# A change to a kernel

A Trainium2 kernel in raw Bass. Each change is traced through the code before it is run; then its result is given, and at the end why.

## The inputs

From the reference program:

~~~python
D_MODEL = 1024
BATCH = 1
SEQ = 1024
DEPTH = 1
DEC_BATCH = 1
DEC_SEQ = 64
PAST_LEN = 2048
CHUNK = 64
SB_HEADS = 16
SB_HEAD_DIM = 64
SB_WIDTH = SB_HEADS * SB_HEAD_DIM
SB_BLOCK = 128
GM_GROUPS = 8
GM_GROUP_DIM = 128
GM_WIDTH = GM_GROUPS * GM_GROUP_DIM
GM_CHUNK = 128
D_FF = 2816
CONV_WIDTH = 3
EPS = 1e-6
IN_WIDTH = 2 * GM_WIDTH + 3 * SB_WIDTH
kernel_name = "hybrid_stream_gmlp_stickbreak_convffn"
_drawn_inputs = setup_inputs
def setup_inputs(seed: int = 0) -> dict:
    key = jax.random.key(seed)
    ks = jax.random.split(key, 32)
    f32 = jnp.float32
    def nrm(k, shape, scale):
        return jax.random.normal(k, shape, f32) * scale
    def gain(k, shape):
        return 1.0 + 0.02 * jax.random.normal(k, shape, f32)
    L = DEPTH
    return {
        "x_prompt": nrm(ks[0], (BATCH, SEQ, D_MODEL), 1.0),
        "x_sample": nrm(ks[1], (DEC_BATCH, DEC_SEQ, D_MODEL), 1.0),
        "cache_sb_k": nrm(ks[2], (L, DEC_BATCH, PAST_LEN, SB_HEADS, SB_HEAD_DIM), 1.0),
        "cache_sb_v": nrm(ks[3], (L, DEC_BATCH, PAST_LEN, SB_HEADS, SB_HEAD_DIM), 1.0),
        "state_ffn_conv": nrm(ks[4], (L, DEC_BATCH, CONV_WIDTH - 1, 2 * D_FF), 1.0),
        "g_pre_mix": gain(ks[5], (L, D_MODEL)),
        "w_in": nrm(ks[6], (L, D_MODEL, IN_WIDTH), D_MODEL ** -0.5),
        "ln_v_g": gain(ks[7], (L, GM_WIDTH)),
        "ln_v_b": nrm(ks[8], (L, GM_WIDTH), 0.02),
        "w_s": nrm(ks[9], (L, GM_GROUPS, GM_CHUNK, GM_CHUNK), 0.5 * GM_CHUNK ** -0.5),
        "b_s": gain(ks[10], (L, GM_GROUPS, GM_CHUNK)),
        "w_gate": nrm(ks[11], (L, D_MODEL, 2 * D_MODEL), D_MODEL ** -0.5),
        "b_gate": nrm(ks[12], (L, 2 * D_MODEL), 0.01),
        "w_branch_a": nrm(ks[13], (L, GM_WIDTH, D_MODEL), GM_WIDTH ** -0.5),
        "w_branch_b": nrm(ks[14], (L, SB_WIDTH, D_MODEL), SB_WIDTH ** -0.5),
        "w_o": nrm(ks[15], (L, D_MODEL, D_MODEL), D_MODEL ** -0.5),
        "g_post_mix": gain(ks[16], (L, D_MODEL)),
        "g_pre_ffn": gain(ks[17], (L, D_MODEL)),
        "w_up": nrm(ks[18], (L, D_MODEL, 2 * D_FF), D_MODEL ** -0.5),
        "w_conv": nrm(ks[19], (L, CONV_WIDTH, 2 * D_FF), CONV_WIDTH ** -0.5),
        "b_conv": nrm(ks[20], (L, 2 * D_FF), 0.02),
        "w_down": nrm(ks[21], (L, D_FF, D_MODEL), D_FF ** -0.5),
        "g_post_ffn": gain(ks[22], (L, D_MODEL)),
    }
def setup_inputs(seed=0):
    import zlib
    import numpy as np
    out = dict(_drawn_inputs(seed))
    spreads = {}
    factors = {'ln_v_g': 22.955,
     'ln_v_b': 24.162,
     'b_s': 5.163,
     'b_gate': 8.0,
     'g_post_mix': 3.481,
     'g_pre_ffn': 2.776,
     'b_conv': 3.462,
     'g_post_ffn': 49.63,
     'cache_sb_k': 3.872}
    for name, (base, spread) in spreads.items():
        noise = np.random.default_rng([zlib.crc32(name.encode()), seed]).standard_normal(out[name].shape)
        drawn = base * np.exp(spread * noise) if base else spread * noise
        out[name] = __import__('jax').numpy.asarray(drawn.astype(out[name].dtype))
    for name, factor in factors.items():
        out[name] = (out[name] * factor).astype(out[name].dtype)
    return out
~~~

## The kernel

This version passes the check below. Parts that the changes do not touch are left out, as marked.

~~~python
import itertools
from contextlib import ExitStack
import concourse.bass as bass
from concourse import mybir
from concourse.alu_op_type import AluOpType as ALU
ACT = mybir.ActivationFunctionType
F32 = mybir.dt.float32
F32R = mybir.dt.float32r
I32 = mybir.dt.int32
P = 128
D = 1024
KT = D // P
SEQ, DEC, PAST = 1024, 64, 2048
# ... lines 14 to 16 left out
FF = 2816
FT = FF // P
GAP = 2
COLS = GAP + SEQ + GAP + DEC
NCH = 3
CH = COLS // NCH
SCOL = GAP + SEQ + GAP
TILES = SEQ // P + 1
SLOT = 1024
FFN_SLOTS = 6
EPS = 1e-6
SCALE = DH ** -0.5
RSQRT_MAGIC = float(0x5F3759DF)
def rows(m):
    return P if m < TILES - 1 else DEC
def col(m):
    return GAP + m * P if m < TILES - 1 else SCOL
class Place:
    def __init__(self, nc, start, size):
        self.nc, self.at, self.end = nc, start, start + size
# ... lines 37 to 55 left out
class Chain:
    def __init__(self, eng, sem, start=0):
        self.eng, self.sem, self.n = eng, sem, start
    def step(self, ins):
        self.n += 1
        ins.then_inc(self.sem, 1)
        self.eng.wait_ge(self.sem, self.n)
class Weights:
# ... lines 64 to 71 left out
        self.raw, self.hi, self.lo = buffers
# ... lines 73 to 90 left out
    def ready(self, pe, n):
        pe.wait_ge(self.split, n * 2 + (self.CREDIT + 2))
def hold(eng, passed):
    eng.sem_inc(passed)
def three_passes(nc, out, stat_hi, stat_lo, mov_hi, mov_lo, first, last):
    nc.tensor.matmul(out, stat_hi, mov_lo, start=first, stop=False)
    nc.tensor.matmul(out, stat_hi, mov_hi, start=False, stop=False)
    return nc.tensor.matmul(out, stat_lo, mov_hi, start=False, stop=last)
def rsqrt_steps(nc, chain, v, y, t, scale):
    vec = nc.vector
    chain.step(vec.tensor_scalar(v, v, scale, EPS, ALU.mult, ALU.add))
    chain.step(vec.tensor_scalar(t.bitcast(I32), v.bitcast(I32), 1, None, ALU.logical_shift_right))
    chain.step(vec.tensor_scalar(y.bitcast(I32), t.bitcast(I32), -1.0, RSQRT_MAGIC, ALU.mult, ALU.add))
    for _ in range(3):
        chain.step(vec.scalar_tensor_tensor(out=t, in0=y, scalar=-0.5, in1=y, op0=ALU.mult, op1=ALU.mult))
        chain.step(vec.tensor_tensor(t, t, v, ALU.mult))
        chain.step(vec.scalar_tensor_tensor(out=y, in0=t, scalar=1.5, in1=y, op0=ALU.add, op1=ALU.mult))
# ... lines 108 to 110 left out
        last = eng.memset(a[:, :, GAP + SEQ:SCOL].bitcast(F32), 0.0)
    return last
PAR = {"b_gate": 0, "b_s": 16, "b_conv": 24, "w_conv0": 128, "w_conv1": 172, "w_conv2": 256,
       "state0": 384, "state1": 428}
MASKED = -1.0e30
class Scratch:
    def __init__(self, nc):
        def dram(name, shape):
            return nc.dram_tensor(name, shape, F32, kind="Internal").ap()
# ... lines 120 to 127 left out
        self.x2 = dram("x2_scratch", (SEQ + DEC, D))
def build_layer(nc, a, o):
# ... lines 130 to 137 left out
    par = small("par", [P, 512])
# ... lines 139 to 154 left out
def feature_part(nc, out, ring, slot, pair, chunk, first=0, count=3 * KT):
    c = slice(chunk * CH, (chunk + 1) * CH)
    for at in range(first, first + count):
# ... lines 158 to 161 left out
        last = nc.tensor.matmul(out[:, 0:CH], stat[:, slot, w], mov[:, k, c], start=(at == 0), stop=(at == 3 * KT - 1))
    return last
def phase_project(nc, a, o, d, ident, par, hT, start, size):
# ... lines 165 to 168 left out
    SLOTS = 3
    WIDE = TILES * P
# ... lines 171 to 177 left out
        return sum(1 for kind in KINDS[:n] if kind in "VKB")
    def splits_before(n):
        return sum(1 for kind in KINDS[:n] if kind in "QKB")
# ... lines 181 to 186 left out
    with ExitStack() as ctx:
        s = Sems(nc, ctx, "p1")
        f = Place(nc, start, size)
        ring = Weights(nc, s, Weights.buffers("p1", SLOTS, f, f))
# ... lines 191 to 194 left out
        hi = [f("p1_hi0", [P, WIDE]), f("p1_hi1", [P, WIDE])]
        lo = [f("p1_lo0", [P, WIDE]), f("p1_lo1", [P, WIDE])]
        tok = [f("p1_tok0", [P, WIDE]), f("p1_tok1", [P, WIDE])]
        par_rows = f("par_rows", [P, 4, P])
        g_row = f("g_pre_row", [P, D])
        lng = f("ln_g_row", [P, D])
        lnb = f("ln_b_row", [P, D])
        junk = f("p1_squares", [P, D])
# ... lines 203 to 205 left out
        ss = f("ss", [P, TILES])
        rstd = f("rstd", [P, TILES])
        tmp = f("rs_tmp", [P, TILES])
# ... lines 209 to 217 left out
        def tiles(buf):
            return buf[:].rearrange("p (m c) -> p m c", c=P)
        with nc.Block() as block:
            @block.sync
            def _(sp):
# ... lines 223 to 283 left out
            def _(pool):
# ... lines 285 to 313 left out
            def _(pe):
# ... lines 315 to 379 left out
            def _(act):
                def square(m):
                    act.wait_ge(s(f"x_ready{m}"), 16)
                    nc.scalar.activation(junk[0:rows(m), :], x_tok[0:rows(m), m, :], ACT.Square,
                                         accum_out=ss[0:rows(m), m:m + 1]).then_inc(s("squares"), 1)
                    act.wait_ge(s("squares"), m + 1)
# ... lines 386 to 401 left out
                def round_off(n):
                    b, kind = n % 2, KINDS[n]
                    if kind == "B":
                        act.wait_ge(s("taken"), 3 * turns_before(n) + 3)
                        src, size = tok[turns_before(n) % 2], WIDE
                    else:
                        act.wait_ge(s("line"), ENDS[n])
                        src, size = line[b], COLS
                    if hi_units(n):
                        act.wait_ge(s(f"hi_stored{b}"), 16 * hi_units(n))
                    if KINDS[n - 2] in "QKB":
                        act.wait_ge(s("lo"), splits_before(n - 2) + 1)
                    nc.scalar.activation(hi[b][:, 0:size].bitcast(F32R), src[:, 0:size], ACT.Copy).then_inc(s("hi"), 1)
                def take(n):
                    t, j = turns_before(n), n % KT
                    for b in range(3):
                        act.wait_ge(s("turned"), 3 * t + b + 1)
                        m0, m1, r = 4 * b, min(4 * b + 4, TILES), rows(4 * b)
                        src = psA[0:r, b, 0:(m1 - m0) * P].rearrange("p (m c) -> p m c", c=P)
                        if KINDS[n] == "V":
                            nc.scalar.activation(v_tok[0:r, m0:m1, j * P:(j + 1) * P], src, ACT.Gelu_apprx_tanh).then_inc(s("taken"), 1)
                            continue
                        if b == 0 and tok_units(t):
                            act.wait_ge(s(f"tok_stored{t % 2}"), 16 * tok_units(t))
                        if b == 0 and KINDS[n - 2] == "B":
                            act.wait_ge(s("lo"), splits_before(n - 2) + 1)
                        nc.scalar.activation(tiles(tok[t % 2])[0:r, m0:m1, :], src, ACT.Copy).then_inc(s("taken"), 1)
# ... lines 429 to 465 left out
            def _(dve):
                ch = Chain(dve, s("dve_chain"))
# ... lines 468 to 511 left out
                for g in range(GROUPS):
# ... lines 513 to 517 left out
                    for t in range(3):
# ... lines 519 to 524 left out
                        bias = bs[:, g, 0:size].unsqueeze(1).to_broadcast([P, count, size])
# ... lines 526 to 529 left out
def phase_prompt_attention(nc, a, d, ident, par, hT, start, size):
# ... lines 531 to 564 left out
    with ExitStack() as ctx:
        s = Sems(nc, ctx, "p4")
        f = Place(nc, start, size)
        ring = Weights(nc, s, Weights.buffers("p4", 2, f, f))
# ... lines 569 to 583 left out
        psD = ctx.enter_context(nc.psum_tensor("p4_psD", [P, 3, 512], F32))
        psY = ctx.enter_context(nc.psum_tensor("p4_psY", [P, 512], F32))
        with nc.Block() as block:
            @block.sync
            def _(sp):
# ... lines 589 to 648 left out
            def _(pool):
# ... lines 650 to 680 left out
            def _(pe):
# ... lines 682 to 759 left out
            def _(act):
# ... lines 761 to 779 left out
                def gate(e):
                    n, c = e // NCH, e % NCH
                    bias = PAR["b_gate"] + (n % 2) * KT + n // 2
# ... lines 783 to 785 left out
                    nc.scalar.activation(gates[:, e % GST, :], psD[:, e % 3, 0:CH], ACT.Sigmoid,
                                         bias=par[:, bias:bias + 1]).then_inc(s("gate"), 1)
# ... lines 788 to 804 left out
            def _(dve):
# ... lines 806 to 833 left out
def phase_sample_attention(nc, a, d, ident, yaT, start, size):
# ... lines 835 to 859 left out
    with ExitStack() as ctx:
        s = Sems(nc, ctx, "p5")
        f = Place(nc, start, size)
        ring = Weights(nc, s, Weights.buffers("p5", 2, f, f))
# ... lines 864 to 883 left out
        psD = ctx.enter_context(nc.psum_tensor("p5_psD", [P, 2, 512], F32))
        psY = ctx.enter_context(nc.psum_tensor("p5_psY", [P, 512], F32))
        halves = (slice(0, DH), slice(DH, P))
        with nc.Block() as block:
            @block.sync
            def _(sp):
# ... lines 890 to 968 left out
            def _(pool):
# ... lines 970 to 1001 left out
            def _(pe):
# ... lines 1003 to 1073 left out
            def _(act):
# ... lines 1075 to 1116 left out
            def _(dve):
# ... lines 1118 to 1183 left out
def phase_merge(nc, a, d, ybT, mgT, rf, rf_size):
    w_b = a["w_branch_b"][0].rearrange("(k p) c -> p k c", p=P)
    SLOTS = 3
    BANKS = 6
# ... lines 1188 to 1192 left out
    with ExitStack() as ctx:
        s = Sems(nc, ctx, "p6")
        f = Place(nc, rf, rf_size)
        ring = Weights(nc, s, Weights.buffers("p6", SLOTS, f, f))
# ... lines 1197 to 1200 left out
        with nc.Block() as block:
            @block.sync
            def _(sp):
# ... lines 1204 to 1224 left out
            def _(pool):
# ... lines 1226 to 1231 left out
            def _(pe):
# ... lines 1233 to 1242 left out
            def _(act):
# ... lines 1244 to 1252 left out
                ready = [0, 0, 0]
# ... lines 1254 to 1265 left out
            def _(dve):
                clear_gaps(nc, nc.vector, *ybT).then_inc(s("gaps"), 1)
                for i, (c, h) in enumerate(LOADS):
                    dve.wait_ge(s("yb_hi"), i + 1)
                    for c0, c1 in SPANS[c]:
                        last = nc.vector.tensor_tensor(ybT[1][:, h * HK:(h + 1) * HK, c0:c1], stage[:, i % 3, :, c0 - c * CH:c1 - c * CH],
                                                       ybT[0][:, h * HK:(h + 1) * HK, c0:c1].bitcast(F32), ALU.subtract)
                    last.then_inc(s("yb_lo"), 1)
                def lo(q):
                    n, c = ORDER[q]
                    dve.wait_ge(s("merged_hi"), q + 1)
                    nc.vector.tensor_tensor(mgT[1][:, n, c * CH:(c + 1) * CH], ta[:, q % BANKS, :],
                                            mgT[0][:, n, c * CH:(c + 1) * CH].bitcast(F32), ALU.subtract).then_inc(s("merged_lo"), 1)
                for q in range(len(ORDER)):
# ... lines 1280 to 1282 left out
                    nc.vector.tensor_tensor(gb[:, b, :], ps[:, b, 0:CH], gb[:, b, :], ALU.mult).then_inc(s("gated"), 1)
                    dve.wait_ge(s("gated"), q + 1)
                    dve.wait_ge(s(f"ta_ready{b}"), 16 * use)
                    nc.vector.tensor_tensor(ta[:, b, :], ta[:, b, :], gb[:, b, :], ALU.add).then_inc(s("merged"), 1)
# ... lines 1287 to 1289 left out
def phase_output(nc, a, ident, mgT, x2_dram, ffn_ring, r0, r0_size, rf, rf_size):
# ... lines 1291 to 1295 left out
    with ExitStack() as ctx:
# ... lines 1297 to 1310 left out
        h2 = f("p7_h2", [P, 2, D])
        junk = f("p7_squares", [P, D])
        own_raw = g("p7_w_raw", [P, RAW - 2, SLOT])
        w_raw = [next_raw[:, 0, :], next_raw[:, 1, :], own_raw[:, 0, :], own_raw[:, 1, :]]
        ss = f("p7_ss", [P, 2, 2])
        rstd = f("p7_rstd", [P, 2, 2])
        tmp = f("p7_tmp", [P, 2, 2])
        ps = ctx.enter_context(nc.psum_tensor("p7_ps", [P, 2, D], F32))
        psT = ctx.enter_context(nc.psum_tensor("p7_psT", [P, 2, KT, P], F32))
        with nc.Block() as block:
            @block.sync
            def _(sp):
# ... lines 1323 to 1332 left out
                sp.dma_start(g_post[:], a["g_post_mix"].to_broadcast([P, D])).then_inc(s("g_ready"), 16)
                sp.dma_start(g_ffn[:], a["g_pre_ffn"].to_broadcast([P, D])).then_inc(s("g_ready"), 16)
                for m in range(TILES):
                    if m >= 2:
                        sp.wait_ge(s("x2_ready"), m - 1)
                    src = a["x_prompt"][0, m * P:(m + 1) * P, :] if m < TILES - 1 else a["x_sample"][0]
                    sp.dma_start(x[0:rows(m), m % 2, :], src).then_inc(s(f"x_ready{m % 2}"), 16)
            @block.gpsimd
            def _(pool):
                for n in range(AHEAD):
                    pool.wait_ge(s(f"next_ready{n}"), 16)
                    nc.gpsimd.tensor_scalar(next_hi[:, n, :], next_raw[:, n, :], 1.0, 0.0, ALU.mult, ALU.add).then_inc(s("next_split"), 1)
                    pool.wait_ge(s("next_split"), 2 * n + 1)
                    nc.gpsimd.tensor_tensor(next_lo[:, n, :], next_raw[:, n, :], next_hi[:, n, :].bitcast(F32),
                                            ALU.subtract).then_inc(s("next_split"), 1)
                for m in range(TILES):
                    pool.wait_ge(s("x2_ready"), m + 1)
                    pool.dma_start(x2_dram[m * P:m * P + rows(m), :], y[0:rows(m), m % 2, :]).then_inc(s(f"x2_stored{m % 2}"), 16)
# ... lines 1351 to 1353 left out
            def _(pe):
                def product(m):
                    for c in range(2):
                        if m >= 2 and c == 0:
                            pe.wait_ge(s("y_scaled"), m - 1)
                        for k in range(KT):
# ... lines 1360 to 1362 left out
                            last = three_passes(
                                nc, ps[0:rows(m), m % 2, c * 512:(c + 1) * 512], mgT[0][:, k, col(m):col(m) + rows(m)],
                                mgT[1][:, k, col(m):col(m) + rows(m)], w_hi[:, slot, at:at + 512],
                                w_lo[:, slot, at:at + 512], k == 0, k == KT - 1)
                    last.then_inc(s("product"), 1)
                def turn(m):
# ... lines 1369 to 1371 left out
                    for k in range(KT):
                        last = nc.tensor.transpose(psT[:, m % 2, k, 0:rows(m)], h2[0:rows(m), m % 2, k * P:(k + 1) * P],
                                                   ident[0:rows(m), 0:rows(m)])
                    last.then_inc(s("h2_turned"), 1)
                product(0)
                product(1)
                for m in range(TILES):
                    if m + 2 < TILES:
                        product(m + 2)
                    turn(m)
            @block.scalar
            def _(act):
                def hi(m):
                    act.wait_ge(s("h2_turned"), m + 1)
                    nc.scalar.activation(h2T[0][:, :, col(m):col(m) + rows(m)], psT[:, m % 2, :, 0:rows(m)],
                                         ACT.Copy).then_inc(s("h2T_hi"), 1)
                for n in range(8):
                    act.wait_ge(s(f"raw_ready{n % RAW}"), 16 * (n // RAW + 1))
                    nc.scalar.activation(w_hi[:, n, :], w_raw[n % RAW], ACT.Copy).then_inc(s("w_hi"), 1)
                act.wait_ge(s("ss_set"), 1)
                for m in range(TILES):
                    r = rows(m)
                    act.wait_ge(s("product"), m + 1)
                    if m >= 2:
                        act.wait_ge(s("h2_ready"), m - 1)
                    nc.scalar.activation(junk[0:r, :], ps[0:r, m % 2, :], ACT.Square,
                                         accum_out=ss[0:r, m % 2, 0:1]).then_inc(s("squares"), 1)
                    act.wait_ge(s("squares"), 2 * m + 1)
                    if m >= LAG:
                        hi(m - LAG)
                    act.wait_ge(s("x2_ready"), m + 1)
                    nc.scalar.activation(junk[0:r, :], y[0:r, m % 2, :], ACT.Square,
                                         accum_out=ss[0:r, m % 2, 1:2]).then_inc(s("squares"), 1)
                    act.wait_ge(s("squares"), 2 * m + 2)
                for m in range(TILES - LAG, TILES):
                    hi(m)
            @block.vector
            def _(dve):
                for n in range(8):
                    dve.wait_ge(s("w_hi"), n + 1)
                    nc.vector.tensor_tensor(w_lo[:, n, :], w_raw[n % RAW], w_hi[:, n, :].bitcast(F32),
                                            ALU.subtract).then_inc(s("w_lo"), 1)
                ch = Chain(dve, s("dve_chain"))
                nc.vector.memset(ss[:], 1.0).then_inc(s("ss_set"), 1)
                ch.step(clear_gaps(nc, nc.vector, *h2T))
                dve.wait_ge(s("g_ready"), 32)
                def lo(m):
                    c = slice(col(m), col(m) + rows(m))
                    dve.wait_ge(s("h2T_hi"), m + 1)
                    nc.vector.tensor_tensor(h2T[1][:, :, c], psT[:, m % 2, :, 0:rows(m)], h2T[0][:, :, c].bitcast(F32),
                                            ALU.subtract).then_inc(s("h2T_lo"), 1)
                for m in range(TILES):
                    r, b = rows(m), m % 2
                    dve.wait_ge(s("squares"), 2 * m + 1)
                    rsqrt_steps(nc, ch, ss[0:r, b, 0:1], rstd[0:r, b, 0:1], tmp[0:r, b, 0:1], 1.0 / D)
                    if m >= 2:
                        dve.wait_ge(s(f"x2_stored{b}"), 16 * (m // 2))
                    nc.vector.scalar_tensor_tensor(out=y[0:r, b, :], in0=ps[0:r, b, :], scalar=rstd[0:r, b, 0:1],
                                                   in1=g_post[0:r, :], op0=ALU.mult, op1=ALU.mult).then_inc(s("y_scaled"), 1)
                    dve.wait_ge(s("y_scaled"), m + 1)
                    dve.wait_ge(s(f"x_ready{b}"), 16 * (m // 2 + 1))
                    nc.vector.tensor_tensor(y[0:r, b, :], y[0:r, b, :], x[0:r, b, :], ALU.add).then_inc(s("x2_ready"), 1)
                    if m >= LAG:
                        lo(m - LAG)
                    dve.wait_ge(s("squares"), 2 * m + 2)
                    rsqrt_steps(nc, ch, ss[0:r, b, 1:2], rstd[0:r, b, 1:2], tmp[0:r, b, 1:2], 1.0 / D)
                    if m >= 2:
                        dve.wait_ge(s("h2_turned"), m - 1)
                    nc.vector.scalar_tensor_tensor(out=h2[0:r, b, :], in0=y[0:r, b, :], scalar=rstd[0:r, b, 1:2],
                                                   in1=g_ffn[0:r, :], op0=ALU.mult, op1=ALU.mult).then_inc(s("h2_ready"), 1)
                for m in range(TILES - LAG, TILES):
                    lo(m)
def phase_ffn(nc, a, o, ident, par, h2T, x2_dram, ffn_ring, ffn_ring_end, r0, r0_size, rf, rf_size):
    w_up = a["w_up"][0].rearrange("(k p) c -> p k c", p=P)
    w_down = a["w_down"][0].rearrange("(f p) c -> f p c", p=P)
    SHARES = 2 * TILES
    CHUNKS = 2 * NCH
# ... lines 1449 to 1455 stand in the diff
        r_ = Place(nc, r0, r0_size)
        ring = Weights(nc, s, ffn_ring)
        acc = r_("p8_acc", [P, TILES, D])
        hid_hi = r_("p8_hid_hi", [P, COLS], F32R)
# ... lines 1460 to 1470 stand in the diff
        junk = nc.alloc_sbuf_tensor_at("p8_squares", [P, D], F32, offset=r1 + (TILES + 1) * D * 4)
# ... lines 1472 to 1477 stand in the diff
            return (b * SHARES + n) % BANKS
# ... lines 1479 to 1488 stand in the diff
                def step(f, b, first):
                    for kind in range(AHEAD if first else 0, 3):
                        src = (w_up[:, :, bass.ds(f * P + kind * FF, P)] if kind < 2
# ... lines 1492 to 1507 stand in the diff
            @block.gpsimd
            def _(pool):
                def step(f, b, first):
                    for kind in range(AHEAD if first else 0, 3):
                        if kind < 2:
                            pool.wait_ge(s("up"), f * CHUNKS + (kind + 1) * NCH)
                        else:
                            pool.wait_ge(s("share"), f * SHARES + SHARES)
# ... lines 1516 to 1531 stand in the diff
                    ring.ready(pe, f * 3 + kind)
                    slot = 3 * b + kind
                    for c in range(NCH):
                        pe.wait_ge(s("up_taken"), f * CHUNKS + (kind * NCH + c + 1))
                        cols = slice(c * CH, (c + 1) * CH)
                        for k in range(KT):
                            w = slice(k * P, (k + 1) * P)
                            last = three_passes(nc, psU[:, up_bank(b, kind, c), 0:CH], ring.hi[:, slot, w], ring.lo[:, slot, w],
                                                h2T[0][:, k, cols], h2T[1][:, k, cols], k == 0, k == KT - 1)
                        last.then_inc(s("up"), 1)
                def down(f, b):
                    ring.ready(pe, f * 3 + 2)
                    pe.wait_ge(s("hid_lo"), f + 2)
                    slot = 3 * b + 2
                    for m in range(TILES):
                        r, c = rows(m), slice(col(m), col(m) + rows(m))
                        for h in range(2):
                            n = 2 * m + h
                            pe.wait_ge(s("added"), f * SHARES + (n + 1))
                            w = slice(h * 512, (h + 1) * 512)
                            three_passes(nc, psD[0:r, share_bank(b, n), :], hid_hi[:, c], hid_lo[:, c], ring.hi[:, slot, w],
                                         ring.lo[:, slot, w], True, True).then_inc(s("share"), 1)
                def step(f, b, first):
                    up(f, b, 0)
# ... lines 1556 to 1564 stand in the diff
                    last = nc.tensor.transpose(psU[0:2 * FT, 0, j * P:(j + 1) * P], tails[:, j, :], ident[:, :])
# ... lines 1566 to 1571 stand in the diff
                            n = kind * NCH + c
                            act.wait_ge(s("up"), f * CHUNKS + (n + 1 + 2 * CHUNKS))
                            if c == 0:
                                act.wait_ge(s("conv"), f * 2 + (kind + 1))
                            nc.scalar.activation(x[kind][:, c * CH:(c + 1) * CH], psU[:, up_bank(b, kind, c), 0:CH],
                                                 ACT.Copy).then_inc(s("up_taken"), 1)
                        act.wait_ge(s("up_taken"), f * CHUNKS + (n + 1 + BANKS))
                        if kind == 0:
                            act.wait_ge(s("hid_lo"), f + 1)
                        else:
                            act.wait_ge(s("hid"), f + 1)
                        at = kind * FT
                        nc.scalar.activation(cv[kind][:, GAP:COLS], x[kind][:, GAP:COLS], ACT.Identity,
                                             scale=par[:, bass.ds(f + (PAR["w_conv2"] + at), 1)],
                                             bias=par[:, bass.ds(f + (PAR["b_conv"] + at), 1)]).then_inc(s("conv_begun"), 1)
                        if kind == 0:
                            act.wait_ge(s("conv"), f * 2 + 3)
                            nc.scalar.activation(cv[0][:, GAP:COLS], cv[0][:, GAP:COLS], ACT.Gelu_apprx_tanh).then_inc(s("gelu"), 1)
# ... lines 1590 to 1601 stand in the diff
                for j in range(4):
                    dst = o["new_conv_prompt" if j < 2 else "new_conv_sample"][0, 0, j % 2].rearrange("(t c) -> t c", c=P)
                    act.dma_start(dst, tail_rows[:, j, :]).then_inc(s("tails_stored"), 16)
# ... lines 1605 to 1612 stand in the diff
                            dve.wait_ge(s("share"), f * SHARES + (n + 1 + 2 * SHARES))
                            nc.vector.tensor_tensor(acc[0:r, m, w], psD[0:r, share_bank(b, n), :], acc[0:r, m, w],
                                                    ALU.add).then_inc(s("added"), 1)
                def convolve(f, kind):
                    at, xk, ck = kind * FT, x[kind], cv[kind]
                    dve.wait_ge(s("conv_begun"), f * 2 + (kind + 1))
                    nc.vector.tensor_copy(tails[:, 0:2, bass.ds(f + at, 1)], xk[:, GAP + SEQ - 2:GAP + SEQ].unsqueeze(2))
                    nc.vector.tensor_copy(tails[:, 2:4, bass.ds(f + at, 1)], xk[:, LAST - 2:LAST].unsqueeze(2)).then_inc(s("tails"), 1)
                    nc.vector.tensor_copy(xk[:, GAP + SEQ:SCOL].unsqueeze(2), state[:, :, bass.ds(f + at, 1)]).then_inc(s("history"), 1)
                    dve.wait_ge(s("history"), f * 2 + (kind + 1))
                    for j in (1, 0):
                        ins = nc.vector.scalar_tensor_tensor(
                            out=ck[:, GAP:COLS], in0=xk[:, j:COLS - GAP + j],
                            scalar=par[:, bass.ds(f + (PAR[f"w_conv{j}"] + at), 1)], in1=ck[:, GAP:COLS],
                            op0=ALU.mult, op1=ALU.add)
                        if j:
                            ins.then_inc(s("conv_half"), 1)
                            dve.wait_ge(s("conv_half"), f * 2 + (kind + 1))
                    ins.then_inc(s("conv"), 1)
                def step(f, b, first):
                    if not first:
                        add_share(f - 1, 1 - b)
                    convolve(f, 0)
                    convolve(f, 1)
                    dve.wait_ge(s("gelu"), f + 1)
                    dve.wait_ge(s("conv"), f * 2 + 4)
                    nc.vector.tensor_tensor(cv[0][:, GAP:COLS], cv[0][:, GAP:COLS], cv[1][:, GAP:COLS], ALU.mult).then_inc(s("hid"), 1)
# ... lines 1640 to 1645 stand in the diff
                dve.sem_inc(s("added"), BANKS)
# ... lines 1647 to 1667 stand in the diff
_OUTS = [("y_prompt", (1, SEQ, D)), ("y_sample", (1, DEC, D)),
         ("new_sb_k_prompt", (1, 1, SEQ, HEADS, DH)), ("new_sb_v_prompt", (1, 1, SEQ, HEADS, DH)),
         ("new_conv_prompt", (1, 1, 2, 2 * FF)),
         ("new_sb_k_sample", (1, 1, DEC, HEADS, DH)), ("new_sb_v_sample", (1, 1, DEC, HEADS, DH)),
         ("new_conv_sample", (1, 1, 2, 2 * FF)), ("new_gmlp_v_sample", (1, 1, DEC, D))]
def kernel(**inputs):
    import numpy as _np
    import concourse.bacc as _bacc
    from concourse import mybir as _mybir
    from concourse.bass_utils import run_bass_kernel_spmd as _run
    nc = _bacc.Bacc("TRN2", target_bir_lowering=False, num_devices=1)
    arrays, ins, outs = {}, {}, {}
    for name in _INS:
        v = _np.ascontiguousarray(inputs[name])
        arrays[f"in_{name}"] = v
        ins[name] = nc.dram_tensor(f"in_{name}", v.shape, _mybir.dt.from_np(v.dtype), kind="ExternalInput").ap()
    for name, shape in _OUTS:
        outs[name] = nc.dram_tensor(f"out_{name}", shape, _mybir.dt.float32, kind="ExternalOutput").ap()
    build_layer(nc, ins, outs)
    r = _run(nc, [arrays], core_ids=[0])
    return tuple(r.results[0][f"out_{name}"] for name, _ in _OUTS)
~~~

## The check

Each version is built for the chip and then run in the instruction-level simulator with its race detector on. The run must end, and the outputs must be finite and agree with the reference within bounds. A version can fail by a data race, a semaphore race, a deadlock, NaN or inf, wrong values, a read of memory that it has not written, or a refusal by the build. The simulator fills memory that was never written with NaN and refuses most reads of bytes that still belong to an earlier tile.

## Change 1, to the kernel above

~~~diff
--- before.py
+++ after.py
@@ -1449,7 +1449,9 @@
     BANKS = 4
     LAST = SCOL + DEC
     AHEAD = Weights.AHEAD
-    EARLY = 6
+    GROUP = 3
+    DIRECT = TILES - GROUP
+    HID_NEEDED = [max(c for c in range(NCH) if c * CH < col(m) + rows(m)) + 1 for m in range(TILES)]
     with ExitStack() as ctx:
         s = Sems(nc, ctx, "p8")
         f_ = Place(nc, ffn_ring_end, rf + rf_size - ffn_ring_end)
@@ -1460,11 +1462,12 @@
         hid_lo = r_("p8_hid_lo", [P, COLS], F32R)
         x = [r_("p8_up_gate", [P, COLS]), r_("p8_up_val", [P, COLS])]
         cv = [r_("p8_conv_gate", [P, COLS]), f_("p8_conv_val", [P, COLS])]
+        last_hi = r_("p8_last_hi", [P, COLS], F32R)
+        last_lo = r_("p8_last_lo", [P, COLS], F32R)
         tails = f_("p8_tails", [P, 4, 2 * FT])
         tail_rows = f_("p8_tail_rows", [2 * FT, 4, P])
         ss = r_("p8_ss", [P, TILES])
         rstd = r_("p8_rstd", [P, TILES])
-        tmp = r_("p8_tmp", [P, TILES])
         r1 = r0 + r0_size
         x2 = nc.alloc_sbuf_tensor_at("p8_x2", [P, TILES, D], F32, offset=r1)
         g_row = nc.alloc_sbuf_tensor_at("p8_g_row", [P, D], F32, offset=r1 + TILES * D * 4)
@@ -1472,6 +1475,8 @@
         psU = ctx.enter_context(nc.psum_tensor("p8_psU", [P, BANKS, 512], F32))
         psD = ctx.enter_context(nc.psum_tensor("p8_psD", [P, BANKS, 512], F32))
         state = par[:, PAR["state0"]:PAR["state0"] + 4 * FT].rearrange("p (j t) -> p j t", j=2)
+        mean, half = psU[:, 1, 0:TILES], psU[:, 1, 16:16 + TILES]
+        normed = psU[:, 2:4, :].rearrange("p b c -> p (b c)")
         def up_bank(b, kind, c):
             return (b * CHUNKS + kind * NCH + c) % BANKS
         def share_bank(b, n):
@@ -1479,10 +1484,13 @@
         def bodies(eng, step, tail):
             step(0, 0, True)
             step(1, 1, False)
-            with eng.Fori(1, FT // 2) as i:
+            with eng.Fori(1, FT // 2 - 1) as i:
                 step(i * 2, 0, False)
                 step(i * 2 + 1, 1, False)
+            step(FT - 2, 0, False)
             tail(FT - 1, 1)
+        def chunk(c):
+            return slice(GAP if c == 0 else c * CH, (c + 1) * CH)
         with nc.Block() as block:
             @block.sync
             def _(sp):
@@ -1492,16 +1500,13 @@
                                else w_down[bass.ds(f, 1), :, :].rearrange("o p (k c) -> (o p) k c", k=KT))
                         ring.load(sp, f * 3 + kind, (3 * b + kind) % 2, src, KT)
                 ring.start_ahead(sp)
-                bodies(sp, step, lambda f, b: None)
+                bodies(sp, step, lambda f, b: step(f, b, False))
                 sp.wait_ge(s("up"), CHUNKS * (FT + 2))
                 sp.dma_start(g_row[:], a["g_post_ffn"].to_broadcast([P, D])).then_inc(s("g_ready"), 16)
                 for m in range(TILES):
                     sp.dma_start(x2[0:rows(m), m, :], x2_dram[m * P:m * P + rows(m), :]).then_inc(s("x2_ready"), 16)
-                for m in (0, 1, 6, 2, 7, 3, 8, 4, 5):
-                    if m < EARLY:
-                        sp.wait_ge(s("dve_added"), m + 1)
-                    else:
-                        sp.wait_ge(s("pool_added"), m - EARLY + 1)
+                for m in range(TILES):
+                    sp.wait_ge(s("finished"), m + 1)
                     dst = o["y_prompt"][0, m * P:(m + 1) * P, :] if m < TILES - 1 else o["y_sample"][0]
                     sp.dma_start(dst, x2[0:rows(m), m, :]).then_inc(s("stored"), 16)
                 sp.wait_ge(s("stored"), 16 * TILES)
@@ -1516,16 +1521,12 @@
                         n = 3 * b + kind
                         ring.split_one(pool, f * 3 + kind, (f - b) * 3 // 2 + n // 2, n, n % 2)
                 ring.start_pool(pool, AHEAD)
-                bodies(pool, step, lambda f, b: None)
+                bodies(pool, step, lambda f, b: step(f, b, False))
                 pool.wait_ge(s("g_ready"), 16)
-                for m in range(EARLY):
+                for m in range(TILES):
                     pool.wait_ge(s("squares"), m + 1)
                     nc.gpsimd.tensor_tensor(acc[0:rows(m), m, :], acc[0:rows(m), m, :], g_row[0:rows(m), :],
                                             ALU.mult).then_inc(s("times_g"), 1)
-                for n, m in enumerate(range(EARLY, TILES)):
-                    pool.wait_ge(s("scaled"), n + 1)
-                    nc.gpsimd.tensor_tensor(x2[0:rows(m), m, :], x2[0:rows(m), m, :], acc[0:rows(m), m, :],
-                                            ALU.add).then_inc(s("pool_added"), 1)
             @block.tensor
             def _(pe):
                 def up(f, b, kind):
@@ -1556,9 +1557,26 @@
                     if not first:
                         down(f - 1, 1 - b)
                     up(f, b, 1)
+                def last(f, b):
+                    up(f, b, 0)
+                    up(f, b, 1)
+                    ring.ready(pe, f * 3 + 2)
+                    pe.wait_ge(s("hid_lo"), f + 1)
+                    for m in range(TILES):
+                        r, c = rows(m), slice(col(m), col(m) + rows(m))
+                        pe.wait_ge(s("last_lo"), HID_NEEDED[m])
+                        for h in range(2):
+                            n = 2 * m + h
+                            pe.wait_ge(s("added"), (f - 1) * SHARES + (n + 1))
+                            w = slice(h * 512, (h + 1) * 512)
+                            out = psD[0:r, share_bank(1 - b, n), :]
+                            three_passes(nc, out, hid_hi[:, c], hid_lo[:, c], ring.hi[:, 5 - 3 * b, w], ring.lo[:, 5 - 3 * b, w],
+                                         True, False)
+                            three_passes(nc, out, last_hi[:, c], last_lo[:, c], ring.hi[:, 3 * b + 2, w], ring.lo[:, 3 * b + 2, w],
+                                         False, True).then_inc(s("share"), 1)
                 pe.sem_inc(s("up"), 2 * CHUNKS)
                 pe.sem_inc(s("share"), 2 * SHARES)
-                bodies(pe, step, down)
+                bodies(pe, step, last)
                 pe.wait_ge(s("up_taken"), CHUNKS * FT + BANKS)
                 pe.wait_ge(s("tails"), 2 * FT)
                 for j in range(4):
@@ -1566,6 +1584,55 @@
                 last.then_inc(s("tails_turned"), 1)
             @block.scalar
             def _(act):
+                def take(f, b, kind, c):
+                    n = kind * NCH + c
+                    act.wait_ge(s("up"), f * CHUNKS + (n + 1 + 2 * CHUNKS))
+                    if c == 0:
+                        act.wait_ge(s("conv"), f * 2 + (kind + 1))
+                    nc.scalar.activation(x[kind][:, c * CH:(c + 1) * CH], psU[:, up_bank(b, kind, c), 0:CH],
+                                         ACT.Copy).then_inc(s("up_taken"), 1)
+                    return f * CHUNKS + (n + 1 + BANKS)
+                def begin(f, kind, cols):
+                    at = kind * FT
+                    return nc.scalar.activation(cv[kind][:, cols], x[kind][:, cols], ACT.Identity,
+                                                scale=par[:, bass.ds(f + (PAR["w_conv2"] + at), 1)],
+                                                bias=par[:, bass.ds(f + (PAR["b_conv"] + at), 1)])
+                def last(f, b):
+                    def value(c):
+                        act.wait_ge(s("up_taken"), take(f, b, 1, c))
+                        if c == 0:
+                            act.wait_ge(s("hid"), f + 1)
+                        begin(f, 1, chunk(c)).then_inc(s("last_begun"), 1)
+                    def round_off(c):
+                        act.wait_ge(s("last_hid"), c + 1)
+                        nc.scalar.activation(last_hi[:, chunk(c)], cv[0][:, chunk(c)], ACT.Copy).then_inc(s("last_hi"), 1)
+                    for c in range(NCH):
+                        taken = take(f, b, 0, c)
+                    act.wait_ge(s("up_taken"), taken)
+                    act.wait_ge(s("hid_lo"), f + 1)
+                    begin(f, 0, slice(GAP, COLS)).then_inc(s("conv_begun"), 1)
+                    value(0)
+                    act.wait_ge(s("conv"), f * 2 + 3)
+                    nc.scalar.activation(cv[0][:, GAP:COLS], cv[0][:, GAP:COLS], ACT.Gelu_apprx_tanh).then_inc(s("gelu"), 1)
+                    value(1)
+                    round_off(0)
+                    value(2)
+                    round_off(1)
+                    round_off(2)
+                def square(m):
+                    act.wait_ge(s("added"), (FT - 2) * SHARES + (2 * m + 2 + BANKS))
+                    nc.scalar.activation(junk[0:rows(m), :], acc[0:rows(m), m, :], ACT.Square,
+                                         accum_out=ss[0:rows(m), m:m + 1]).then_inc(s("squares"), 1)
+                    act.wait_ge(s("squares"), m + 1)
+                    if m % GROUP == GROUP - 1:
+                        nc.scalar.activation(mean[:, m - GROUP + 1:m + 1], ss[:, m - GROUP + 1:m + 1], ACT.Copy).then_inc(s("mean"), 1)
+                def scaled(m):
+                    r = rows(m)
+                    act.wait_ge(s("rstd"), m // GROUP + 1)
+                    act.wait_ge(s("times_g"), m + 1)
+                    if m:
+                        act.wait_ge(s("finished"), m)
+                    nc.scalar.activation(normed[0:r, :], acc[0:r, m, :], ACT.Copy, scale=rstd[0:r, m:m + 1]).then_inc(s("scaled"), 1)
                 def step(f, b, first):
                     for kind in range(2):
                         for c in range(NCH):
@@ -1590,12 +1657,11 @@
                     act.wait_ge(s("hid"), f + 2)
                     nc.scalar.activation(hid_hi[:, GAP:COLS], cv[0][:, GAP:COLS], ACT.Copy).then_inc(s("hid_hi"), 1)
                 act.sem_inc(s("up_taken"), BANKS)
-                bodies(act, step, lambda f, b: None)
+                bodies(act, step, last)
                 for m in range(TILES):
-                    act.wait_ge(s("added"), (FT - 1) * SHARES + (2 * m + 2 + BANKS))
-                    nc.scalar.activation(junk[0:rows(m), :], acc[0:rows(m), m, :], ACT.Square,
-                                         accum_out=ss[0:rows(m), m:m + 1]).then_inc(s("squares"), 1)
-                    act.wait_ge(s("squares"), m + 1)
+                    square(m)
+                    if m >= GROUP:
+                        scaled(m - GROUP)
                 act.wait_ge(s("tails_turned"), 1)
                 nc.scalar.activation(tail_rows[:], psU[0:2 * FT, 0, :].rearrange("p (j c) -> p j c", j=4), ACT.Copy).then_inc(s("tail_rows"), 1)
                 act.wait_ge(s("tail_rows"), 1)
@@ -1605,8 +1671,8 @@
                 act.wait_ge(s("tails_stored"), 16 * 4)
             @block.vector
             def _(dve):
-                def add_share(f, b):
-                    for m in range(TILES):
+                def add_share(f, b, tiles=range(TILES)):
+                    for m in tiles:
                         for h in range(2):
                             n, r = 2 * m + h, rows(m)
                             w = slice(h * 512, (h + 1) * 512)
@@ -1640,6 +1706,54 @@
                     dve.wait_ge(s("hid_hi"), f + 1)
                     nc.vector.tensor_tensor(hid_lo[:, GAP:COLS], cv[0][:, GAP:COLS], hid_hi[:, GAP:COLS].bitcast(F32),
                                             ALU.subtract).then_inc(s("hid_lo"), 1)
+                def last(f, b):
+                    convolve(f, 0)
+                    at = FT
+                    for c in range(NCH):
+                        cols = chunk(c)
+                        dve.wait_ge(s("last_begun"), c + 1)
+                        if c == NCH - 1:
+                            nc.vector.tensor_copy(tails[:, 0:2, bass.ds(f + at, 1)], x[1][:, GAP + SEQ - 2:GAP + SEQ].unsqueeze(2))
+                            nc.vector.tensor_copy(tails[:, 2:4, bass.ds(f + at, 1)], x[1][:, LAST - 2:LAST].unsqueeze(2)).then_inc(s("tails"), 1)
+                            nc.vector.tensor_copy(x[1][:, GAP + SEQ:SCOL].unsqueeze(2), state[:, :, bass.ds(f + at, 1)]).then_inc(s("history"), 1)
+                            dve.wait_ge(s("history"), f * 2 + 2)
+                        for j in (1, 0):
+                            ins = nc.vector.scalar_tensor_tensor(
+                                out=cv[1][:, cols], in0=x[1][:, cols.start - GAP + j:cols.stop - GAP + j],
+                                scalar=par[:, bass.ds(f + (PAR[f"w_conv{j}"] + at), 1)], in1=cv[1][:, cols],
+                                op0=ALU.mult, op1=ALU.add)
+                            ins.then_inc(s("last_conv"), 1)
+                            dve.wait_ge(s("last_conv"), 2 * c + 2 - j)
+                        if c == 0:
+                            dve.wait_ge(s("gelu"), f + 1)
+                        nc.vector.tensor_tensor(cv[0][:, cols], cv[0][:, cols], cv[1][:, cols], ALU.mult).then_inc(s("last_hid"), 1)
+                        dve.wait_ge(s("last_hi"), c + 1)
+                        nc.vector.tensor_tensor(last_lo[:, cols], cv[0][:, cols], last_hi[:, cols].bitcast(F32),
+                                                ALU.subtract).then_inc(s("last_lo"), 1)
+                def normalise(g):
+                    c = slice(GROUP * g, GROUP * g + GROUP)
+                    dve.wait_ge(s("mean"), g + 1)
+                    v, t, y = mean[:, c], half[:, c], rstd[:, c]
+                    ch.step(nc.vector.tensor_scalar(v, v, 1.0 / D, EPS, ALU.mult, ALU.add))
+                    ch.step(nc.vector.tensor_scalar(t.bitcast(I32), v.bitcast(I32), 1, None, ALU.logical_shift_right))
+                    ch.step(nc.vector.tensor_scalar(y.bitcast(I32), t.bitcast(I32), -1.0, RSQRT_MAGIC, ALU.mult, ALU.add))
+                    ch.step(nc.vector.tensor_scalar(v, v, -0.5, 0.0, ALU.mult, ALU.add))
+                    for _ in range(3):
+                        ch.step(nc.vector.tensor_tensor(t, v, y, ALU.mult))
+                        ch.step(nc.vector.tensor_tensor(t, t, y, ALU.mult))
+                        ch.step(nc.vector.scalar_tensor_tensor(out=y, in0=t, scalar=1.5, in1=y, op0=ALU.add, op1=ALU.mult))
+                    dve.sem_inc(s("rstd"), 1)
+                def finish(m):
+                    r = rows(m)
+                    dve.wait_ge(s("x2_ready"), 16 * (m + 1))
+                    if m < DIRECT:
+                        dve.wait_ge(s("scaled"), m + 1)
+                        nc.vector.tensor_tensor(x2[0:r, m, :], normed[0:r, :], x2[0:r, m, :], ALU.add).then_inc(s("finished"), 1)
+                        return
+                    dve.wait_ge(s("times_g"), m + 1)
+                    dve.wait_ge(s("rstd"), m // GROUP + 1)
+                    nc.vector.scalar_tensor_tensor(out=x2[0:r, m, :], in0=acc[0:r, m, :], scalar=rstd[0:r, m:m + 1],
+                                                   in1=x2[0:r, m, :], op0=ALU.mult, op1=ALU.add).then_inc(s("finished"), 1)
                 dve.sem_inc(s("conv"), 2)
                 dve.sem_inc(s("hid"), 1)
                 dve.sem_inc(s("hid_lo"), 1)
@@ -1647,21 +1761,18 @@
                 nc.vector.memset(acc[:], 0.0)
                 nc.vector.memset(ss[:], 1.0).then_inc(s("acc_clear"), 1)
                 dve.wait_ge(s("acc_clear"), 1)
-                bodies(dve, step, add_share)
-                dve.wait_ge(s("squares"), TILES)
+                bodies(dve, step, last)
                 ch = Chain(dve, s("dve_chain"))
-                rsqrt_steps(nc, ch, ss[:], rstd[:], tmp[:], 1.0 / D)
-                dve.wait_ge(s("x2_ready"), 16 * TILES)
-                dve.wait_ge(s("g_ready"), 16)
-                for m in (0, 6, 1, 7, 2, 8, 3, 4, 5):
-                    r = rows(m)
-                    if m < EARLY:
-                        dve.wait_ge(s("times_g"), m + 1)
-                        nc.vector.scalar_tensor_tensor(out=x2[0:r, m, :], in0=acc[0:r, m, :], scalar=rstd[0:r, m:m + 1],
-                                                       in1=x2[0:r, m, :], op0=ALU.mult, op1=ALU.add).then_inc(s("dve_added"), 1)
-                    else:
-                        nc.vector.scalar_tensor_tensor(out=acc[0:r, m, :], in0=acc[0:r, m, :], scalar=rstd[0:r, m:m + 1],
-                                                       in1=g_row[0:r, :], op0=ALU.mult, op1=ALU.mult).then_inc(s("scaled"), 1)
+                for m in range(TILES):
+                    add_share(FT - 2, 0, (m,))
+                    if m % GROUP == 0 and m:
+                        normalise(m // GROUP - 1)
+                    if m > GROUP:
+                        finish(m - GROUP - 1)
+                finish(DIRECT - 1)
+                normalise(TILES // GROUP - 1)
+                for m in range(DIRECT, TILES):
+                    finish(m)
 _INS = ["x_prompt", "x_sample", "cache_sb_k", "cache_sb_v", "state_ffn_conv", "g_pre_mix", "w_in", "ln_v_g", "ln_v_b",
         "w_s", "b_s", "w_gate", "b_gate", "w_branch_a", "w_branch_b", "w_o", "g_post_mix", "g_pre_ffn", "w_up",
         "w_conv", "b_conv", "w_down", "g_post_ffn"]
~~~

### Trace

1. Hunks in diff order.
 - Constants: `EARLY` goes. `GROUP=3`, `DIRECT=6` and `HID_NEEDED` arrive.
 - Buffers: `last_hi` and `last_lo` are added to `r_`, and `tmp` is removed. `mean` and `half` alias psU bank 1. `normed` aliases psU banks 2 and 3.
 - `bodies`: the loop ends one pair earlier, then runs `step(20)` and `tail(21, 1)`. `chunk(c)` is added.
 - SP: its tail runs the step. Stores wait on `finished`.
 - Pool: `times_g` runs for all nine tiles, and the `pool_added` loop goes.
 - PE: `last` fuses the down products of f=20 and f=21.
 - ACT: `last`, `square` and `scaled` are added, with semaphores `last_begun`, `last_hi`, `mean` and `scaled`.
 - DVE: `last`, `normalise` and `finish` are added. The wait on `x2_ready` becomes one per tile.

2. Loop bounds. FT=22, so `Fori(1, 10)` gives f=2..19, then f=20 with b=0, then the tail with f=21, b=1. SP and Pool run `step(f, b, False)` at 21, so every load and split still occurs once. Pool's kind 2 at f=21 waits for `share` at 21*18+18=396. With the initial 36 that is 360 shares, f=0..19, which PE finishes in step 20. No cycle here.

3. PE `last`. `hid_lo >= 22` equals the initial 1 plus f=0..20, so hid_hi and hid_lo hold f=20. Slots: `5 - 3 * b` is 2 (f=20) and `3 * b + 2` is 5 (f=21). The `added` wait is 360+n+1; the counter stands at 4+360=364 after step 20, so n=0..3 pass and n=4 waits for the first add. Bank n%4 follows f=19's last bank, 35%4=3. Flags: start on the first pass only and stop on the sixth, one group in one bank. Correct accumulation.

4. `HID_NEEDED`. CH=364. m=0 ends at 130, giving 1; m=2 ends at 386, giving 2; m=5 ends at 770, giving 3; m=8 gives 3. Each `last_lo` follows its `last_hi` because DVE waits `last_hi >= c + 1` first. All columns read are written.

5. Chunked convolution. Could DVE read columns of x[1] that ACT is writing? For chunk 0 the reads run through column 362, while `take` 1 writes from 364. Chunk 1 reads up to 726 and `take` 2 writes from 728. History columns 1026:1028 are overwritten only after `last_begun` reaches 3, so ACT's read is done. Counts: `conv` reaches 2+42+1=45, which is what the gelu wait f*2+3 asks; `history` reaches 44=f*2+2; `tails` reaches 44=2*FT; `last_conv` waits are 2c+1 and 2c+2. `value(1)` precedes `round_off(0)` on ACT, but `value(1)` needs only PE's up, so no cycle. Closed.

6. Bank 1: can ACT write `mean` while DVE works there? Group 1's copy follows `square(5)`, which needs `added` for m=5. DVE issues that add after `normalise(0)` at m=3, whose chain steps have each been waited. Group 2 needs m=8, after `normalise(1)` at m=6. Group 0 is ordered by `mean >= 1`. PE's tail transposes use bank 0 only, after `up_taken` 136. No collision.

7. Banks 2 and 3: `scaled(m)` waits `finished >= m`, and `finish(m)` waits `scaled >= m + 1`, so ACT writes and DVE reads alternate. `finish` runs 0..8 in order; `scaled` runs 0..5, matching DIRECT=6. First trip: DVE at m=4 waits for scaled(0), needing rstd 1 (`normalise(0)` at m=3) and times_g 1. Last: `finish(5)` needs scaled(5), after square(8), whose add is already issued. No deadlock.

8. Operand rules in `normalise` and `finish`: each two-input DVE instruction has one PSUM input (v or t with y in SBUF; `normed` with x2). Outputs in PSUM are 4-byte. v is scaled by -0.5, so t=-0.5·v·y² and y=(t+1.5)y is the old step. ss[64:128, 8] holds the memset 1.0. Pool touches only SBUF. The values are right. For space, r0_size is in left-out lines, so the sum cannot be formed.

9. `x2_ready`. SP issues, with no wait between them, nine loads `sp.dma_start(x2[0:rows(m), m, :], ...).then_inc(s("x2_ready"), 16)`. Previously DVE waited once, `16 * TILES` = 144, which only all nine can meet. Now `finish(m)` has `dve.wait_ge(s("x2_ready"), 16 * (m + 1))`: 16, 32, 48 and so on. Does 16 prove that tile 0 landed? The Trainium skill's DMA page says completion is not FIFO per issuing engine, that each of up to 16 engines adds its own +1, and that with two DMAs in flight on one semaphore the later one's early increments can fill the earlier one's count. All nine may be in flight, so 16 may be eight engines of load 0 plus eight of load 1, or others. Load 8 has 64 rows, also 16 engines.

10. Could another wait restore the order? DVE's `finish(0)` also waits `scaled >= 1`. That leads to times_g and through Pool to `g_ready` 16, the g_row load, issued before the x2 loads. It says nothing about x2. `finish` reads and writes x2[0:r, m, :], so nothing else orders it against load m until 144, at m=8. In actual time the loads may be long finished, but no edge proves it. Other loads in the printed code use separate names, `x_ready{m}`, `next_ready{n}`, `raw_ready{...}`, where several are in flight. The suspicion stands.

11. SP's own waits: `finished >= m + 1` is incremented by DVE alone in order, and stores share `stored`, waited only at its full 16*9. Fine.

12. Weighing. The arithmetic, banks and counts close. The remaining fault is the partial wait on `x2_ready`, a wait that different DMAs' increments can meet, with an unordered x2 access as its consequence. The semaphore form is met at the wait itself, before the access, so a semaphore race is forecast. The remaining doubt is whether the detector credits order to loads on one queue.

Verdict before the run: it fails with a semaphore race (chance of passing: 12 in 100).

### Result

The version failed with a semaphore race.

~~~text
SemaphoreRace: DVE (I-19786) waits for semaphore $106 p8_x2_ready >= 16, which can be met by SP (I-17149) (incremented it to 16) and also by SP (I-17157) (incremented it to 144): on hardware the wait may pass after either.
~~~

## Trying a fix

Step 9 already found this fault: DVE's wait for `p8_x2_ready >= 16` ($106) is `finish(0)`'s, and SP's increments to 16 and to 144 are the first and ninth x2 loads. One semaphore per tile supplies the missing identity and keeps the per-tile waits.

~~~diff
--- before.py
+++ after.py
@@ -1505,5 +1505,5 @@
                 sp.dma_start(g_row[:], a["g_post_ffn"].to_broadcast([P, D])).then_inc(s("g_ready"), 16)
                 for m in range(TILES):
-                    sp.dma_start(x2[0:rows(m), m, :], x2_dram[m * P:m * P + rows(m), :]).then_inc(s("x2_ready"), 16)
+                    sp.dma_start(x2[0:rows(m), m, :], x2_dram[m * P:m * P + rows(m), :]).then_inc(s(f"x2_ready{m}"), 16)
                 for m in range(TILES):
                     sp.wait_ge(s("finished"), m + 1)
@@ -1746,5 +1746,5 @@
                 def finish(m):
                     r = rows(m)
-                    dve.wait_ge(s("x2_ready"), 16 * (m + 1))
+                    dve.wait_ge(s(f"x2_ready{m}"), 16)
                     if m < DIRECT:
                         dve.wait_ge(s("scaled"), m + 1)
~~~

Each `x2_ready{m}` receives 16 from exactly one load, so a wait for 16 proves that this tile has landed, before `finish(m)` touches it. `stored` and `tails_stored` are waited only at their full totals. The patch needs eight more semaphores in phase 8, likely available since phase 1 also numbers its names by tile. A second fault in the new tail, hidden by this early message, remains possible, though the bank and count orders close. Chance of passing: 85 in 100.

The patched version passed the check.

The run confirms that sixteen per tile on its own semaphore passes the check, and that the eight extra semaphores fit, which the try only called likely; the patched version was not run on a chip. The patch cures the fault and adds no order beyond each tile's own load. It gives up neither overlap nor any part of the change, only semaphores. No other printed place shows the same slip.

## Why change 1 failed

The rule that decides the case is in the Trainium skill's DMA page. Completion is not FIFO per issuing engine, and a DMA's engines post their +1 separately, so early increments of a later load can fill the count of an earlier one. Before the change DVE waited for `16 * TILES`, a total that only all nine loads together reach.

By that page a chip is exposed too: `finish(0)` could add to stale `x2`, or a late load could overwrite its result. That harm is not run.

The trace in hindsight. The forecast was right, and step 9 decided it.

One claim in step 10 is too wide: "Other loads in the printed code use separate names ... where several are in flight". In `phase_output` the `g_post` and `g_ffn` loads are issued back to back on one `g_ready`. They are safe because DVE waits the full 32, so the full total protects as well as separate names.

The counts of steps 2 to 7 recount correctly (396, 364, 45, 44, 136). Step 8 formed no space sum, because `r0_size` is in left-out lines. Its claim that each two-input DVE instruction in `normalise` and `finish` has one PSUM input is too wide: for tiles from `DIRECT` on, `finish` reads `acc` and `x2`, both in SBUF. The rule asks for at most one PSUM input, so the conclusion holds.

The result settles the doubt in step 12 for this wait: in judging it, the checker credits no order to the increments of these loads, which SP issues in sequence. The patched version, which changes only the semaphores that the loads increment and the wait on them, supports the steps that closed.

To carry over. When several DMAs that may be in flight together share a semaphore, and a wait asks for less than their total, check whether the increments of DMAs that the wait does not mean can help to reach its threshold. The full total of all DMAs that may be in flight on that semaphore shows that their data landed.
